# A change to a kernel

A Trainium2 kernel in Tile for eight cores. Each change is traced through the code before it is run; then its result is given, and at the end why.

## The inputs

From the reference program:

~~~python
D_MODEL = 1024
BATCH = 1
SEQ = 128
DEPTH = 4
DEC_BATCH = 1
DEC_SEQ = 512
PAST_LEN = 128
GRID_W = 64
N_MIXERS = 3
N_HEADS = 16
N_KV_HEADS = 4
HEAD_DIM = D_MODEL // N_HEADS
Q_PER_KV = N_HEADS // N_KV_HEADS
QKV_DIM = (N_HEADS + 2 * N_KV_HEADS) * HEAD_DIM
WINDOW = 128
BLOCK = 128
ROPE_THETA = 10000.0
POOL_WINDOWS = (2, 4, 8, 16)
N_POOL_GROUPS = 4
POOL_GROUP_DIM = D_MODEL // N_POOL_GROUPS
N_FFT_GROUPS = 4
FFT_GROUP_DIM = D_MODEL // N_FFT_GROUPS
D_FF = ((8 * D_MODEL // 3 + 127) // 128) * 128
CONV_W = 3
EPS = 1e-6
NEG_INF = -1e30
N_ATTN_LAYERS = (DEPTH + 2) // 3
N_POOL_LAYERS = (DEPTH + 1) // 3
N_FFT_LAYERS = DEPTH // 3
kernel_name = 'hybrid_diffusion_prefix_trunk_step'
_drawn_inputs = setup_float32
def setup_float32(seed: int = 0) -> dict:
    key = jax.random.key(0)
    ks = jax.random.split(key, 24)
    def nrm(k, shape, scale=1.0):
        return jax.random.normal(k, shape, jnp.float32) * scale
    cache_shape = (DEC_BATCH, N_ATTN_LAYERS, PAST_LEN, N_KV_HEADS, HEAD_DIM)
    return {
        'x_prompt': nrm(ks[0], (BATCH, SEQ, D_MODEL)),
        'x_sample': nrm(ks[1], (DEC_BATCH, DEC_SEQ, D_MODEL)),
        'cache_k': nrm(ks[2], cache_shape),
        'cache_v': nrm(ks[3], cache_shape),
        'c': nrm(ks[4], (DEC_BATCH, D_MODEL)),
        'c_ctx': nrm(ks[5], (D_MODEL,)),
        'norm_mix': 1.0 + nrm(ks[6], (DEPTH, D_MODEL), 0.1),
        'norm_ffn': 1.0 + nrm(ks[7], (DEPTH, D_MODEL), 0.1),
        'ada_w': nrm(ks[8], (DEPTH, D_MODEL, 6 * D_MODEL), 0.5 * D_MODEL ** -0.5),
        'ada_b': nrm(ks[9], (DEPTH, 6 * D_MODEL), 0.02),
        'attn_w_qkv': nrm(ks[10], (N_ATTN_LAYERS, D_MODEL, QKV_DIM), D_MODEL ** -0.5),
        'attn_q_norm': 1.0 + nrm(ks[11], (N_ATTN_LAYERS, HEAD_DIM), 0.1),
        'attn_k_norm': 1.0 + nrm(ks[12], (N_ATTN_LAYERS, HEAD_DIM), 0.1),
        'attn_sink': nrm(ks[13], (N_ATTN_LAYERS, N_HEADS)),
        'attn_w_o': nrm(ks[14], (N_ATTN_LAYERS, N_HEADS * HEAD_DIM, D_MODEL), (N_HEADS * HEAD_DIM) ** -0.5),
        'pool_w': nrm(ks[15], (N_POOL_LAYERS, N_POOL_GROUPS, POOL_GROUP_DIM, POOL_GROUP_DIM), POOL_GROUP_DIM ** -0.5),
        'pool_scale': 1.0 + nrm(ks[16], (N_POOL_LAYERS, D_MODEL), 0.1),
        'fnet_w': nrm(ks[17], (N_FFT_LAYERS, D_MODEL, D_MODEL), D_MODEL ** -0.5),
        'ffn_w_in': nrm(ks[18], (DEPTH, D_MODEL, 2 * D_FF), D_MODEL ** -0.5),
        'ffn_conv_w': nrm(ks[19], (DEPTH, CONV_W, 2 * D_FF), CONV_W ** -0.5),
        'ffn_conv_b': nrm(ks[20], (DEPTH, 2 * D_FF), 0.02),
        'ffn_w_out': nrm(ks[21], (DEPTH, D_FF, D_MODEL), D_FF ** -0.5),
    }
def setup_float32(seed=0):
    import zlib
    import numpy as np
    out = dict(_drawn_inputs(seed))
    spreads = {}
    factors = {'cache_k': 3.174, 'attn_q_norm': 8.0, 'attn_sink': 8.0, 'ffn_conv_b': 5.079}
    for name, (base, spread) in spreads.items():
        noise = np.random.default_rng([zlib.crc32(name.encode()), seed]).standard_normal(out[name].shape)
        drawn = base * np.exp(spread * noise) if base else spread * noise
        out[name] = __import__('jax').numpy.asarray(drawn.astype(out[name].dtype))
    for name, factor in factors.items():
        out[name] = (out[name] * factor).astype(out[name].dtype)
    return out
def setup_inputs():
    return {k: jnp.asarray(v).astype(jnp.bfloat16) for k, v in setup_float32(0).items()}
~~~

## The kernel

This version passes the check below. Parts that the changes do not touch are left out, as marked.

~~~python
import math
import numpy as np
import ml_dtypes
from concourse import mybir, bass
M8 = ("core_a", "core_b", "hbm")
ALU = mybir.AluOpType
ACT = mybir.ActivationFunctionType
AX = mybir.AxisListType
BF = mybir.dt.bfloat16
F32 = mybir.dt.float32
I32 = mybir.dt.int32
EPS = 1e-6
P = 128
CH = [(256, 0), (256, 0), (128, 1)]
# ... lines 15 to 31 left out
def _tables():
# ... lines 33 to 45 left out
    rope = np.tile(np.stack([cos, sin], 0).reshape(2, 4, 128, 1, 64), (1, 1, 1, 3, 1))
# ... lines 47 to 80 left out
def kernel(tc, ins, outs):
    nc = tc.nc
    V, S, G, T, SP = nc.vector, nc.scalar, nc.gpsimd, nc.tensor, nc.sync
    groups = [list(range(8))]
    tabs = {k: nc.inline_tensor(v, name="tab_" + k) for k, v in _tables().items()}
# ... lines 86 to 89 left out
    with st:
        st.enter_context(tc.manual_schedule())
        cp = st.enter_context(tc.sbuf_pool(name="const", bufs=1))
        wp = st.enter_context(tc.sbuf_pool(name="wts", bufs=2))
        kp = st.enter_context(tc.sbuf_pool(name="work", bufs=2))
        sp = st.enter_context(tc.sbuf_pool(name="small", bufs=2))
        pp = st.enter_context(tc.psum_pool(name="psum", bufs=1))
        def ps(shape, dt, tag, bufs):
            return pp.tile(shape, dt, name="ps_" + tag, tag=tag, bufs=bufs)
        def after(inst, mark):
            if mark is not None:
                tc.add_manual_dep(inst.ins, mark.ins.name, mybir.DependencyInfo(mybir.DependencyClass.Sync, mybir.DependencyReason.DATA), reason="pace loads")
        def load(out, in_, mark=None):
# ... lines 103 to 109 stand in the diff
        S.dma_start(out=rows[16:40, :], in_=ins["ada_b"].rearrange("l (t p) -> (l t) p", p=P))
        S.dma_start(out=rows[40:44, :], in_=ins["norm_mix"][:, :])
        S.dma_start(out=rows[44:48, :], in_=ins["norm_ffn"][:, :])
        G.dma_start(out=rows[48:49, :], in_=ins["pool_scale"][:, :])
        adaw = {}
# ... lines 115 to 122 stand in the diff
        G.dma_start(out=xin[:, 0:4, :], in_=ins["x_sample"][0].rearrange("(t p) c -> p t c", p=P))
        G.dma_start(out=xin[:, 4, :], in_=ins["x_prompt"][0])
        wqkv = {}
        wo = {}
        def load_qkv(j, mark=None):
            t = wq1 if j == 1 else cp.tile([P, 8, 256], BF, name=f"wqkv{j}")
            src = ins["attn_w_qkv"][j].rearrange("(k p) c -> p k c", p=P)
            load(t[:, :, 0:128], src[:, :, bass.ds(pid * 128, 128)], mark)
            load(t[:, :, 128:192], src[:, :, bass.ds((pid // 2) * 64 + 1024, 64)], mark)
            load(t[:, :, 192:256], src[:, :, bass.ds((pid // 2) * 64 + 1280, 64)], mark)
            wqkv[j] = t
        def load_wo(j, mark=None):
            t = cp.tile([P, 8, P], BF, name=f"wo{j}")
            load(t[:], ins["attn_w_o"][j].rearrange("(k p) c -> p k c", p=P), mark)
# ... lines 137 to 140 left out
        rope = wq1[:].rearrange("p k c -> p (k c)")[:, 0:1536].rearrange("p (a f) -> p a f", a=2)
        identf = cp.tile([P, P], F32, name="identf")
        sink = cp.tile([P, 2, 16], BF, name="sink")
        gqk = cp.tile([P, 2, 2, 64], BF, name="gqk")
        ckin = cp.tile([P, 2, 2, 64], BF, name="ckin")
# ... lines 146 to 155 stand in the diff
                load(ckin[:, j, 0, :].unsqueeze(1), ins["cache_k"][0, j][:, bass.ds(pid // 2, 1), :], mark)
                load(cv[:, j, :].unsqueeze(1), ins["cache_v"][0, j][:, bass.ds(pid // 2, 1), :], mark)
            load(identf[:], tabs["identf"][:, :], mark)
        def load_conv(mark):
            for h in range(2):
                load(cw[12 * h:12 * h + 12, 0:352], ins["ffn_conv_w"].rearrange("l t c -> (l t) c")[:, bass.ds(pid * 352 + 2816 * h, 352)], mark)
                load(cw[24 + 4 * h:28 + 4 * h, 0:352], ins["ffn_conv_b"][:, bass.ds(pid * 352 + 2816 * h, 352)], mark)
# ... lines 163 to 166 left out
        def load_ffn(l, mark=None):
            a = winb[l % 2]
            src = ins["ffn_w_in"][l].rearrange("(k p) c -> p k c", p=P)
# ... lines 170 to 199 left out
        NT = [n // P for n, _ in CH]
        WID = [n + 2 * (n // P) for n, _ in CH]
        Hb = [[cp.tile([P, 8, WID[c] // 2], F32, name=f"H{g}_{c}") for c in range(3)] for g in range(2)]
        Ob = [cp.tile([P, 8, CH[c][0]], BF, name=f"O{c}") for c in range(3)]
        Zb = [cp.tile([P, 8, CH[c][0]], BF, name=f"Z{c}") for c in range(3)]
# ... lines 205 to 210 left out
        def bcast(dst, src, **kw):
            s = cc.sems[sem_i[0]]
            sem_i[0] += 1
            inc = cc.remote_dma_broadcast_einops(dst, src, remote_sem=s, **kw)
# ... lines 215 to 223 stand in the diff
        own = {}
        trig = {}
# ... lines 226 to 232 stand in the diff
                V.tensor_tensor(out=ms[:], in0=pa[:], in1=(ms[:] if h else adab[:, l, :].unsqueeze(2).broadcast_to([P, 6, 2])), op=ALU.add)
            trig[l] = bcast(Mb[:, l], ms[:].rearrange("p t c -> p (t c)"), repeat="R p f -> S p R f")
            yield
        def ada_own(l):
            mv = Mb[:, l].rearrange("p r (t c) -> p (r t) c", c=2).rearrange("p (m j) c -> p m j c", m=6)
            o = cp.tile([P, 6, 2], F32, name=f"own{l}")
            V.tensor_copy(o[:].unsqueeze(2), mv[:, :, bass.ds(pidv, 1), :])
            gs = cp.tile([P, 2, 2], F32, name=f"gs{l}")
            for w in range(2):
                V.scalar_tensor_tensor(out=gs[:, w, :], in0=o[:, 3 * w + 1, :], scalar=1.0, in1=cols[:, 40 + 4 * w + l:41 + 4 * w + l].broadcast_to([P, 2]), op0=ALU.add, op1=ALU.mult)
            sh = cp.tile([P, 2, 8, 2], BF, name=f"sh{l}")
            own[l] = (o, gs, sh)
        def ada_shift(l):
            mv = Mb[:, l].rearrange("p r (t c) -> p (r t) c", c=2).rearrange("p (m j) c -> p m j c", m=6)
            V.tensor_copy(own[l][2][:], mv[:, 0::3, :, :])
        for _ in ada(0):
# ... lines 249 to 259 stand in the diff
            S.activation(out=sq[:], in_=xc[c][:], func=ACT.Square)
            sq0.append(sq)
# ... lines 262 to 268 stand in the diff
        def prep_rope(j):
            g3 = gq8[:, j, :].rearrange("p (h d) -> p h d", h=3)
            V.tensor_copy(g3[:, 0:2, :], gqk[:, j, 0, :].unsqueeze(1).broadcast_to([P, 2, 64]))
            V.tensor_scalar(out=g3[:, 2, :], in0=gqk[:, j, 1, :], scalar1=8.0, scalar2=None, op0=ALU.mult)
            g4 = gq8[:, j, :].rearrange("p (g s e) -> p g s e", s=2, e=16)
            gw = sp.tile([P, 192], BF, name="gw", tag="gw")
            w4 = gw[:].rearrange("p (g s e) -> p g s e", s=2, e=16)
            for s_ in range(2):
                V.tensor_copy(w4[:, :, s_, :], g4[:, :, 1 - s_, :])
            V.tensor_tensor(out=cg[:, j], in0=rope[:, 0].rearrange("p (t f) -> p t f", t=4), in1=gq8[:, j, :].unsqueeze(1).broadcast_to([P, 4, 192]), op=ALU.mult)
            V.tensor_tensor(out=sg_[:, j], in0=rope[:, 1].rearrange("p (t f) -> p t f", t=4), in1=gw[:].unsqueeze(1).broadcast_to([P, 4, 192]), op=ALU.mult)
        sinks = cp.tile([P, 2, 2], F32, name="sinks")
        nsink = cp.tile([P, 2, 2], F32, name="nsink")
        ckT = cp.tile([P, 2, P], BF, name="ckT")
        def prep_attn():
            V.tensor_copy(sinks[:].unsqueeze(2), sink[:].rearrange("p j (k t) -> p j k t", t=2)[:, :, bass.ds(pidv, 1), :])
            V.tensor_scalar(out=nsink[:], in0=sinks[:], scalar1=-1.0, scalar2=None, op0=ALU.mult)
            for j in range(2):
                G.tensor_copy(ckin[:, j, 1, :], ckin[:, j, 0, :])
                pt = ps([P, P], BF, "tp", 1)
                T.transpose(pt[:], ckin[:, j].rearrange("p a d -> p (a d)"), ident[:])
                V.tensor_copy(ckT[:, j, :], pt[:])
        convc = cp.tile([P, 3, 32], F32, name="convc")
        convs = cp.tile([P, 3, 8], F32, name="convs")
        def prep_conv():
            for t in range(3):
                pt = ps([P, 32], BF, "tp", 1)
                T.transpose(pt[:], cw[:, t * P:(t + 1) * P], ident[0:32, 0:32])
                V.tensor_copy(convc[:, t, :], pt[:])
            V.tensor_reduce(out=convs[:], in_=convc[:, :, 0:24].rearrange("p t (g k) -> p t g k", k=3), axis=AX.X, op=ALU.add)
        ffc = {}
        def prep_ffn(l):
            sh = own[l][2]
            pw_ = ps([P, 6, 2], F32, "tp", 1)
            for mt in range(3):
                for h in range(2):
                    for k in range(8):
                        T.matmul(pw_[:, 2 * mt + h, :], lhsT=win[l][:, k, h, mt * P:(mt + 1) * P], rhs=sh[:, 1, k, :], start=(k == 0), stop=(k == 7))
            pad = kp.tile([P, 6, 2], BF, name="pad", tag="pad")
            V.tensor_scalar(out=pad[:], in0=pw_[:], scalar1=-1.0, scalar2=None, op0=ALU.mult)
            cb = kp.tile([P, 6, 2], F32, name="cb", tag="cb")
            cvv = convs[:].rearrange("p t (h l) -> p t h l", h=2)[:, :, :, l].unsqueeze(3).broadcast_to([P, 3, 2, 2])
            cbb = convc[:, :, 24:32].rearrange("p t (h l) -> p t h l", h=2)[:, :, :, l].unsqueeze(3).broadcast_to([P, 3, 2, 2])
            c4 = cb[:].rearrange("p (t h) c -> p t h c", h=2)
            V.tensor_tensor(out=c4, in0=pw_[:].rearrange("p (t h) c -> p t h c", h=2), in1=cvv, op=ALU.mult)
            V.tensor_tensor(out=c4, in0=c4, in1=cbb, op=ALU.add)
            dg = kp.tile([P, 6, 3, P], BF, name="dg", tag="dg", bufs=1)
            for mt in range(3):
                for h in range(2):
                    for i in range(3):
                        q = 12 * h + 3 * l + i
# ... lines 320 to 329 stand in the diff
                V.tensor_copy(b[:], pb[:])
                bias[j, cd] = b
                yield
        Wcs = cp.tile([P, 8, 256], BF, name="Wcs")
        def prep_fft():
            fv = fw[:].rearrange("p (g j) c -> p g j c", j=2)
# ... lines 336 to 342 stand in the diff
                    yield
        fsv = cp.tile([P, 2], F32, name="fsv")
        def prep_fsv(l):
            pv = ps([P, 2], F32, "tp", 1)
            for k in range(8):
                T.matmul(pv[:], lhsT=Wcs[:, k, 0:P], rhs=own[l][2][:, 0, k, :], start=(k == 0), stop=(k == 7))
            yield
            for cd, L in ((0, 512), (1, 128)):
                V.tensor_scalar(out=fsv[:, cd:cd + 1], in0=pv[:, cd:cd + 1], scalar1=math.sqrt(L / 256), scalar2=None, op0=ALU.mult)
        bg = []
        def fill(n):
            while n > 0 and bg:
                try:
                    next(bg[0])
                    n -= 1
                except StopIteration:
                    bg.pop(0)
        def drain():
            while bg:
                fill(1)
# ... lines 363 to 369 left out
        def send_a(l, w, c):
            n, cd = CH[c]
# ... lines 372 to 376 left out
        def send_b(c):
            n, cd = CH[c]
# ... lines 379 to 381 left out
            pq = ps([P, 2], F32, "tp", 1)
# ... lines 383 to 386 left out
            return bcast(Hb[g][c][:], hf[:], repeat="R p f -> S p R f")
        def recv(c):
            n = CH[c][0]
            Hf = cur[c]
            v = sp.tile([P, NT[c]], F32, name="ssv", tag=f"ssv{c}")
            V.tensor_reduce(out=v[:], in_=Hf[:, :, n // 2:].rearrange("p r t -> p t r"), axis=AX.X, op=ALU.add)
            r = sp.tile([P, NT[c]], F32, name="rr", tag=f"rr{c}")
            rsqrt(r[:], v[:], NT[c])
            return Hf[:].bitcast(BF), r
        def add_x(c, psum, gain):
# ... lines 397 to 409 stand in the diff
                self.nt = NT[c]
            def rotate(self):
                j, c, nt = self.j, self.c, self.nt
# ... lines 413 to 419 stand in the diff
                if cd == 1:
                    V.tensor_tensor(out=t1[:, 0, :], in0=qf[:, 0, 0:192], in1=gq8[:, j, :], op=ALU.mult)
                else:
                    t2 = kp.tile([P, nt, 192], BF, name="rt2", tag="rt2", bufs=2)
                    V.tensor_tensor(out=t1[:], in0=qf[:, :, 0:192], in1=cg[:, j, 2 * c:2 * c + nt, :], op=ALU.mult)
                    for i in range(nt):
                        for s_ in range(2):
                            q4 = qf[:, i, 0:192].rearrange("p (g s e) -> p g s e", s=2, e=16)
                            o4 = t2[:, i].rearrange("p (g s e) -> p g s e", s=2, e=16)
                            sn = sg_[:, j, 2 * c + i, :].rearrange("p (g s e) -> p g s e", s=2, e=16)
                            V.tensor_tensor(out=o4[:, :, s_, :], in0=q4[:, :, 1 - s_, :], in1=sn[:, :, s_, :], op=ALU.mult)
# ... lines 431 to 440 left out
            def scale(self):
                c, nt, qk, ri, qf = self.c, self.nt, self.qk, self.ri, self.qf
                for i in range(nt):
                    V.tensor_scalar(out=qk[:, i, 128:256].rearrange("p (a d) -> p a d", a=2), in0=self.t1[:, i, 128:192].unsqueeze(1).broadcast_to([P, 2, 64]), scalar1=ri[:, i, 2:3], scalar2=None, op0=ALU.mult)
                yn = kp.tile([P, nt, 2], F32, name="yn", tag=f"yn{c}")
                V.tensor_scalar(out=yn[:], in0=ri[:, :, 0:2], scalar1=-1.0, scalar2=None, op0=ALU.mult)
                if c == 2:
                    self.kvs = kp.tile([P, 128], BF, name="kvs", tag="kvs")
                    G.tensor_copy(self.kvs[:, 0:64], qk[:, 0, 128:192])
                    G.tensor_copy(self.kvs[:, 64:128], qf[:, 0, 192:256])
                for i in range(nt):
                    vt[2 * c + i] = qf[:, i, 192:256]
# ... lines 453 to 459 stand in the diff
                (V.tensor_copy if i == 0 else S.copy)(t[:], pt[:])
                qkT[2 * c + i] = t
        def at_keys(j, t):
            if t == 4:
                return [(qkT[t][:, 128:256], vt[t], None)]
            keys = []
            for d in (-1, 0, 1):
                if 0 <= t + d < 4:
                    keys.append((qkT[t + d][:, 128:256], vt[t + d], None if d == 0 else (d + 1) // 2))
            keys.append((ckT[:, j, :], cv[:, j, :], None))
            return keys
        att = {}
        os_t = {}
        def at_mm(j, t):
            keys = at_keys(j, t)
            nk = len(keys)
# ... lines 476 to 482 stand in the diff
                        T.matmul(sc[:, a * P:(a + 1) * P], lhsT=ident[:], rhs=masks[:, mk, :], start=False, stop=True)
                scs.append(sc)
# ... lines 485 to 514 stand in the diff
                (V.tensor_copy if h == 0 else S.copy)(pT[:, 0:nk * P], pt[:, 0:nk * P])
                d["pT"].append(pT)
        def at_pv(t):
# ... lines 518 to 524 stand in the diff
            V.tensor_tensor(out=den[:], in0=den[:], in1=es[:], op=ALU.add)
            V.reciprocal(den[:], den[:])
            on = kp.tile([P, P], BF, name="on", tag="on")
            V.tensor_tensor(out=on[:].rearrange("p (h d) -> p h d", h=2), in0=po[:].rearrange("p (h d) -> p h d", h=2), in1=den[:].unsqueeze(2).broadcast_to([P, 2, 64]), op=ALU.mult)
            d["on"] = on
        def at_out(t):
            c, i = (t // 2, t % 2)
            if i == 0:
                os_t[c] = kp.tile([P, CH[c][0]], BF, name="os", tag=f"os{c}")
            pt = ps([P, P], BF, "tp", 1)
            T.transpose(pt[:], att[t]["on"][:], ident[:])
            V.tensor_copy(os_t[c][:, i * P:(i + 1) * P], pt[:])
# ... lines 537 to 552 stand in the diff
            a.scale()
            b.norms()
            qkv_tr(0, a.qk)
            at_mm(j, 0)
# ... lines 557 to 595 stand in the diff
            p = Post(j, 2, qkv_mm(j, 2, H), r)
            yield
            p.rotate()
            p.norms()
            yield
            p.scale()
            qkv_tr(2, p.qk)
            yield
            at_mm(j, 4)
            at_max(j, 4)
            at_exp(4)
            yield
            at_pt(4)
            yield
            at_pv(4)
            bcast(KV[j][:], p.kvs[:], repeat="R p f -> S p R f")
            yield
            at_out(4)
            yield
        def out_p(l, j):
            pm_ = wo_mm(j, 2)
            add_x(2, pm_[:], own[l][0][:, 2, 1:2])
            send_a(l, 1, 2)
            for i_out, off in ((2, 0), (3, 64)):
                SP.dma_start(out=outs[i_out][0, j], in_=KV[j][:].rearrange("p (g b) f -> p g b f", b=2)[:, :, 0, off:off + 64])
            yield
# ... lines 622 to 628 stand in the diff
            if eng == 0:
                S.activation(out=y[:, 0:w], in_=py[:], func=ACT.Copy, scale=r[:, i:i + 1])
# ... lines 631 to 639 stand in the diff
                tin = (0, 1, 2) if c == 0 else (1, 2, 3)
                for a, t in enumerate(tin):
# ... lines 642 to 648 stand in the diff
            else:
                for t in range(4):
                    for s_ in range(2):
                        off = (t * 2 + s_) * 512 + 256 * c
                        T.matmul(po[:], lhsT=ys[t][:, s_ * P:(s_ + 1) * P], rhs=dftL[:, off:off + 256], start=(t == 0 and s_ == 0), stop=(t == 3 and s_ == 1))
            return po
        def fft_shift(l, c):
            cd = CH[c][1]
            if c != 1:
                V.scalar_tensor_tensor(out=xc[c][:, 0:1], in0=fsv[:, cd:cd + 1], scalar=own[l][0][:, 2, cd:cd + 1], in1=xc[c][:, 0:1], op0=ALU.mult, op1=ALU.add)
        MIX = {1: (pool_mm, Wp, 128), 2: (fft_mm, Wcs, 256)}
        def mix_s(l):
            mm, W, w = MIX[l]
# ... lines 662 to 667 left out
            ys = {t: tok_mm(hr[t // 2][0], t % 2, W, w, hr[t // 2][1], t, t % 2) for t in range(4)}
            fill(1)
            for c in range(2):
                po = mm(c, ys)
# ... lines 672 to 676 left out
        def mix_p(l):
            mm, W, w = MIX[l]
# ... lines 679 to 681 left out
            H, r = recv(2)
            ys = {4: tok_mm(H, 0, W, w, r, 4, 0)}
            yield
            po = mm(2, ys)
# ... lines 686 to 692 left out
        acts = [cp.tile([P, 3, CH[c][0]], BF, name=f"act{c}") for c in range(3)]
        def edges(l, cd):
            V.tensor_copy(us[cd][:, :, 0::us[cd].shape[2] - 1], ffc[l][0][:, :, cd:cd + 1].broadcast_to([P, 6, 2]))
        def scale_diag(c):
            H, r = recv(c)
            rh = sp.tile([P, NT[c]], BF, name="rh", tag=f"rh{c}")
            V.tensor_copy(rh[:], r[:])
            rl = sp.tile([P, NT[c]], F32, name="rl", tag=f"rl{c}")
            V.tensor_tensor(out=rl[:], in0=r[:], in1=rh[:], op=ALU.subtract)
            D = kp.tile([P, 2, NT[c], P], BF, name="rD", tag=f"zs{c}", bufs=1)
            for e, sc in enumerate((r, rl)):
                for i in range(NT[c]):
                    V.tensor_scalar(out=D[:, e, i, :], in0=ident[:], scalar1=sc[:, i:i + 1], scalar2=None, op0=ALU.mult)
            return H, D
        class Up:
            def __init__(self, l, c):
                self.l, self.c = l, c
                self.n, self.cd = CH[c]
                self.base = 1 + (256 if c == 1 else 0)
                self.rb = kp.tile([P, self.n], F32, name="rb", tag=f"rb{c}", bufs=1)
                self.late = []
            def diag(self):
                self.D = scale_diag(self.c)[1]
            def evac(self, m, pu):
# ... lines 717 to 729 stand in the diff
                    self.late.append((m, pu))
                    for a in self.late:
                        self.evac(*a)
                else:
                    self.evac(m, pu)
                return i
        def conv(l, c, mt):
# ... lines 737 to 743 stand in the diff
                    T.matmul(pc[:, h, :], lhsT=dg[:, m, i, :], rhs=us[cd][:, m, base - 1 + i:base - 1 + i + n], start=(i == 0), stop=(i == 2))
            sg = kp.tile([P, 256], BF, name="sg", tag="sg", bufs=2)
            S.activation(out=sg[:, 0:n], in_=pc[:, 0, :], func=ACT.Silu, bias=cb[:, 2 * mt, cd:cd + 1])
            V.scalar_tensor_tensor(out=acts[c][:, mt, :], in0=pc[:, 1, :], scalar=cb[:, 2 * mt + 1, cd:cd + 1], in1=sg[:, 0:n], op0=ALU.add, op1=ALU.mult)
        zs_t = {}
        def down(l, c, mo):
# ... lines 750 to 756 stand in the diff
            (S.copy if mo % 2 else V.tensor_copy)(zs_t[c][:, mo, :], pd[:])
            if mo == 7:
# ... lines 759 to 770 stand in the diff
                i = u0.step(m)
                if m == 0 and hook:
                    hook(i)
# ... lines 774 to 784 stand in the diff
                elif m == 5:
                    conv(l, 0, 1)
            drain()
# ... lines 788 to 792 left out
            for mo in range(4):
                down(l, 0, mo)
# ... lines 795 to 801 left out
            if l == 3:
# ... lines 803 to 808 left out
                drain()
# ... lines 810 to 818 left out
            drain()
        def ffn_p(l):
            edges(l, 1)
            u = Up(l, 2)
            u.diag()
            for m in range(6):
                u.step(m)
                yield
            for mt in range(3):
                conv(l, 2, mt)
                yield
            for mo in range(0, 8, 2):
                down(l, 2, mo)
                down(l, 2, mo + 1)
                yield
        def z_p(l):
            zsum(l, 2)
            send_a(l + 1, 0, 2)
            yield
            send_b(2)
            yield
        def store(c):
# ... lines 841 to 847 stand in the diff
                F = Ob[c][:].rearrange("p a b -> p (a b)")[:, i * 1024:(i + 1) * 1024]
                bcast(F.rearrange("p (r f) -> p r f", r=8), ft[:], repeat="R p f -> S p R f")
                dst = outs[1][0, t * P:(t + 1) * P, :] if cd == 0 else outs[0][0]
                SP.dma_start(out=dst, in_=F)
        ada_own(0)
        for c, (n, cd) in enumerate(CH):
            hf = kp.tile([P, WID[c] // 2], F32, name=f"hs{c}", tag=f"hs{c}")
            V.tensor_scalar(out=hf[:].bitcast(BF)[:, 0:n], in0=xc[c][:], scalar1=own[0][1][:, 0, cd:cd + 1], scalar2=None, op0=ALU.mult)
            V.tensor_scalar(out=hf[:, n // 2:], in0=pq0[:, 2 * c:2 * c + NT[c]], scalar1=EPS / 8, scalar2=None, op0=ALU.add)
# ... lines 857 to 884 stand in the diff
            load_ada(2, sent[0])
            yield
# ... lines 887 to 893 stand in the diff
            load_ffn(2, m)
        def late1():
            load_ada(3, sent[0])
            yield
        ffn_s(1, [z_p(0), ada(2), mix_p(1), late1()], [ffn_p(1), prep_fft(), prep_fsv(2)], hk1, lambda: (ada_own(2), ada_shift(2)))
        mix_s(2)
        prep_ffn(2)
        def hk2(m):
            load_ffn(3, m)
        def late2():
            load_qkv(1, sent[0])
# ... lines 905 to 911 stand in the diff
        def last():
            yield from ffn_p(3)
            zsum(3, 2)
# ... lines 915 to 918 stand in the diff
~~~

## The check

Each version is built for the chip and then run in the instruction-level simulator with its race detector on. The run must end, and the outputs must be finite and agree with the reference within bounds. A version can fail by a data race, a semaphore race, a deadlock, NaN or inf, wrong values, a read of memory that it has not written, or a refusal by the build. The simulator fills memory that was never written with NaN and refuses most reads of bytes that still belong to an earlier tile. Tile gives a tile its slot at its first write; tiles of one tag take their slots in the order in which the code first writes them, while other ready work may be reordered; a deadlock over slots is found when the kernel is built.

## Change 1, to the kernel above

~~~diff
--- before.py
+++ after.py
@@ -103,7 +103,6 @@
             after(SP.dma_start(out=out, in_=in_), mark)
         ident = cp.tile([P, P], BF, name="ident")
         rows = cp.tile([64, P], BF, name="rows")
-        V.memset(rows[:], 0.0)
         S.dma_start(out=rows[0:8, :], in_=ins["c"].rearrange("b (k p) -> (b k) p", p=P))
         S.dma_start(out=rows[8:16, :], in_=ins["c_ctx"].rearrange("(k p) -> k p", p=P))
         S.dma_start(out=ident[:], in_=tabs["ident"][:, :])
@@ -115,8 +114,9 @@
         def load_ada(l, mark=None):
             t = wp.tile([P, 8, 768], BF, name="adaw", tag="adaw", bufs=1)
             src = ins["ada_w"][l].rearrange("(k p) c -> p k c", p=P)
-            for h in range(2):
-                load(t[:, 4 * h:4 * h + 4], src[:, 4 * h:4 * h + 4], mark)
+            w = 4 if l else 2
+            for h in range(0, 8, w):
+                load(t[:, h:h + w], src[:, h:h + w], mark)
             adaw[l] = t
         load_ada(0)
         xin = cp.tile([P, 5, P], BF, name="xin")
@@ -146,10 +146,10 @@
         cv = cp.tile([P, 2, 64], BF, name="cv")
         cw = cp.tile([32, 384], BF, name="cw")
         V.memset(cw[:], 0.0)
-        S.dma_start(out=gqk[:, :, 0, :], in_=ins["attn_q_norm"].rearrange("j d -> (j d)").partition_broadcast(P).rearrange("p (j d) -> p j d", j=2))
-        S.dma_start(out=gqk[:, :, 1, :], in_=ins["attn_k_norm"].rearrange("j d -> (j d)").partition_broadcast(P).rearrange("p (j d) -> p j d", j=2))
-        load(rope, tabs["rope"][:, :, :])
         def load_small(mark):
+            load(gqk[:, :, 0, :], ins["attn_q_norm"].rearrange("j d -> (j d)").partition_broadcast(P).rearrange("p (j d) -> p j d", j=2), mark)
+            load(gqk[:, :, 1, :], ins["attn_k_norm"].rearrange("j d -> (j d)").partition_broadcast(P).rearrange("p (j d) -> p j d", j=2), mark)
+            load(rope, tabs["rope"][:, :, :], mark)
             load(masks[:], tabs["masks"][:, :, :], mark)
             load(sink[:], ins["attn_sink"].rearrange("j h -> (j h)").partition_broadcast(P).rearrange("p (j h) -> p j h", j=2), mark)
             for j in range(2):
@@ -215,9 +215,9 @@
             cc.wait_inc(s, inc, acquire=[dst])
             return cc.last_trigger
         pt = ps([P, 64], BF, "tp", 1)
-        T.transpose(pt[:], rows[:], ident[0:64, 0:64])
+        T.transpose(pt[:, 0:49], rows[0:49, :], ident[0:49, 0:49])
         cols = cp.tile([P, 64], F32, name="cols")
-        V.tensor_copy(cols[:], pt[:])
+        V.tensor_copy(cols[:, 0:49], pt[:, 0:49])
         csil = cp.tile([P, 8, 2], BF, name="csil")
         S.activation(out=csil[:].rearrange("p k c -> p c k"), in_=cols[:, 0:16].rearrange("p (c k) -> p c k", c=2), func=ACT.Silu)
         adab = cols[:, 16:40].rearrange("p (l t) -> p l t", l=4)
@@ -226,7 +226,7 @@
         def ada(l):
             ms = sp.tile([P, 6, 2], F32, name="ms", tag="ms")
             for h in range(2):
-                pa = ps([P, 6, 2], F32, "mm", 4)
+                pa = ps([P, 6, 2], F32, "mm", 3)
                 for t in range(6):
                     for k in range(4):
                         T.matmul(pa[:, t, :], lhsT=adaw[l][:, 4 * h + k, t * P:(t + 1) * P], rhs=csil[:, 4 * h + k, :], start=(k == 0), stop=(k == 3))
@@ -249,11 +249,11 @@
             pass
         xc = [cp.tile([P, n], F32, name=f"x{c}") for c, (n, _) in enumerate(CH)]
         sq0 = []
-        pq0 = ps([P, 8], F32, "sc", 3)
+        pq0 = ps([P, 8], F32, "sc", 4)
         for c in range(3):
             for i in range(NT[c]):
                 t = 2 * c + i
-                pt = ps([P, P], BF, "mm", 4)
+                pt = ps([P, P], BF, "mm", 3)
                 T.transpose(pt[:], xin[:, t, :], ident[:])
                 (V.tensor_copy if i == 0 else S.copy)(xc[c][:, i * P:(i + 1) * P], pt[:])
             sq = kp.tile([P, CH[c][0]], BF, name=f"sq{c}", tag=f"sq{c}")
@@ -262,7 +262,6 @@
         for c in range(3):
             for i in range(NT[c]):
                 T.matmul(pq0[:, 2 * c + i:2 * c + i + 1], lhsT=sq0[c][:, i * P:(i + 1) * P], rhs=ones[:], start=True, stop=True)
-        load_small(trig[0])
         gq8 = cp.tile([P, 2, 192], BF, name="gq8")
         cg = cp.tile([P, 2, 4, 192], BF, name="cg")
         sg_ = cp.tile([P, 2, 4, 192], BF, name="sg_")
@@ -320,10 +319,10 @@
                         V.tensor_scalar(out=dg[:, 2 * mt + h, i, :], in0=ident[:], scalar1=convc[:, mt, q:q + 1], scalar2=None, op0=ALU.mult)
             ffc[l] = (pad, cb, dg)
         bias = {}
-        def prep_bias(l, j):
+        def prep_bias(l, j, conds=(0, 1)):
             sh = own[l][2]
-            for cd in range(2):
-                pb = ps([P, 256], F32, "sc", 3)
+            for cd in conds:
+                pb = ps([P, 256], F32, "sc", 4)
                 for k in range(8):
                     T.matmul(pb[:], lhsT=sh[:, 0, k, cd:cd + 1].broadcast_to([P, P]), rhs=wqkv[j][:, k, :], start=(k == 0), stop=(k == 7))
                 b = kp.tile([P, 256], F32, name="qb", tag=f"rb{cd}", bufs=1)
@@ -336,7 +335,7 @@
             wv = Wcs[:].rearrange("p (g t) c -> p g t c", t=2)
             for ct in range(2):
                 for s_ in range(2):
-                    pf = ps([P, 4, P], F32, "sc", 3)
+                    pf = ps([P, 4, P], F32, "sc", 4)
                     for jt in range(2):
                         T.matmul(pf[:], lhsT=dftD[:, jt, s_, ct * P:(ct + 1) * P], rhs=fv[:, :, jt, :], start=(jt == 0), stop=(jt == 1))
                     V.tensor_copy(wv[:, :, ct, s_ * P:(s_ + 1) * P], pf[:])
@@ -397,13 +396,11 @@
             V.scalar_tensor_tensor(out=xc[c][:], in0=psum, scalar=gain, in1=xc[c][:], op0=ALU.mult, op1=ALU.add)
         qkT, vt, ys = {}, {}, {}
         def qkv_mm(j, c, H):
-            pqs = []
+            pq = ps([P, NT[c], 256], F32, "mm", 3)
             for i in range(NT[c]):
-                pq = ps([P, 256], F32, "mm", 4)
                 for k in range(8):
-                    T.matmul(pq[:], lhsT=H[:, k, i * P:(i + 1) * P], rhs=wqkv[j][:, k, :], start=(k == 0), stop=(k == 7))
-                pqs.append(pq)
-            return pqs
+                    T.matmul(pq[:, i, :], lhsT=H[:, k, i * P:(i + 1) * P], rhs=wqkv[j][:, k, :], start=(k == 0), stop=(k == 7))
+            return pq
         class Post:
             def __init__(self, j, c, pqs, r):
                 self.j, self.c, self.pqs, self.r = j, c, pqs, r
@@ -413,7 +410,7 @@
                 cd = CH[c][1]
                 self.qf = qf = kp.tile([P, nt, 256], BF, name="qf", tag=f"qf{nt}", bufs=2)
                 for i in range(nt):
-                    V.scalar_tensor_tensor(out=qf[:, i, :], in0=self.pqs[i][:], scalar=self.r[:, i:i + 1], in1=bias[j, cd][:], op0=ALU.mult, op1=ALU.add)
+                    V.scalar_tensor_tensor(out=qf[:, i, :], in0=self.pqs[:, i, :], scalar=self.r[:, i:i + 1], in1=bias[j, cd][:], op0=ALU.mult, op1=ALU.add)
                 self.sq = kp.tile([P, nt, 192], F32, name="qsq", tag=("zs0" if c == 0 else "zs1" if c == 1 else "zs2"), bufs=1)
                 S.activation(out=self.sq[:], in_=qf[:, :, 0:192], func=ACT.Square)
                 self.t1 = t1 = kp.tile([P, nt, 192], BF, name="rt1", tag="rt1", bufs=2)
@@ -453,7 +450,7 @@
                     ys[2 * c + i] = (ri[:, i, 0:2], yn[:, i, :])
         def qkv_tr(c, qk):
             for i in range(NT[c]):
-                pt = ps([P, 256], BF, "mm", 4)
+                pt = ps([P, 256], BF, "mm", 3)
                 T.transpose(pt[:, 0:128], qk[:, i, 0:128], ident[:])
                 T.transpose(pt[:, 128:256], qk[:, i, 128:256], ident[:])
                 t = kp.tile([P, 256], BF, name="qkT", tag=f"qkT{2 * c + i}", bufs=1)
@@ -476,7 +473,7 @@
             scs = []
             for h in range(2):
                 hs = slice(64 * h, 64 * h + 64)
-                sc = ps([P, nk * P], F32, "sc", 3)
+                sc = ps([P, nk * P], F32, "sc", 4)
                 for a, (kt, _, mk) in enumerate(keys):
                     T.matmul(sc[:, a * P:(a + 1) * P], lhsT=qkT[t][hs, 0:128], rhs=kt[hs, :], start=True, stop=(mk is None))
                     if mk is not None:
@@ -485,30 +482,27 @@
             att[t] = dict(keys=keys, scs=scs)
         def at_max(j, t):
             d = att[t]
+            nk = len(d["keys"])
             mx = sp.tile([P, 2], F32, name="mx", tag="mx")
-            for h in range(2):
-                V.tensor_reduce(out=mx[:, h:h + 1], in_=d["scs"][h][:], axis=AX.X, op=ALU.max)
-            d["nm"] = nm = sp.tile([P, 2], F32, name="nm", tag="nm", bufs=3)
-            V.tensor_tensor(out=nm[:], in0=mx[:], in1=ys[t][1], op=ALU.mult)
-            V.tensor_tensor(out=nm[:], in0=nm[:], in1=nsink[:, j, :], op=ALU.min)
+            nm = sp.tile([P, 2], F32, name="nm", tag="nm", bufs=3)
             d["es"] = es = sp.tile([P, 2], F32, name="es", tag="es", bufs=3)
-            V.tensor_tensor(out=es[:], in0=sinks[:, j, :], in1=nm[:], op=ALU.add)
-        def at_exp(t):
-            d = att[t]
-            nk = len(d["keys"])
             d["den"] = den = sp.tile([P, 2], F32, name="den", tag="den", bufs=3)
             d["prs"] = []
             for h in range(2):
+                V.tensor_reduce(out=mx[:, h:h + 1], in_=d["scs"][h][:], axis=AX.X, op=ALU.max)
+                V.scalar_tensor_tensor(out=nm[:, h:h + 1], in0=mx[:, h:h + 1], scalar=ys[t][1][:, h:h + 1], in1=nsink[:, j, h:h + 1], op0=ALU.mult, op1=ALU.min)
                 pr = kp.tile([P, 512], BF, name="pr", tag="pr", bufs=4)
-                S.activation(out=pr[:, 0:nk * P], in_=d["scs"][h][:], func=ACT.Exp, bias=d["nm"][:, h:h + 1], scale=ys[t][0][:, h:h + 1], accum_out=den[:, h:h + 1])
+                S.activation(out=pr[:, 0:nk * P], in_=d["scs"][h][:], func=ACT.Exp, bias=nm[:, h:h + 1], scale=ys[t][0][:, h:h + 1], accum_out=den[:, h:h + 1])
                 d["prs"].append(pr)
-            S.activation(out=d["es"][:], in_=d["es"][:], func=ACT.Exp)
+            V.tensor_tensor(out=es[:], in0=sinks[:, j, :], in1=nm[:], op=ALU.add)
+        def at_exp(t):
+            S.activation(out=att[t]["es"][:], in_=att[t]["es"][:], func=ACT.Exp)
         def at_pt(t):
             d = att[t]
             nk = len(d["keys"])
             d["pT"] = []
             for h in range(2):
-                pt = ps([P, 512], BF, "mm", 4)
+                pt = ps([P, 512], BF, "mm", 3)
                 for a in range(nk):
                     T.transpose(pt[:, a * P:(a + 1) * P], d["prs"][h][:, a * P:(a + 1) * P], ident[:])
                 pT = kp.tile([P, 512], BF, name="pT", tag="pT", bufs=3)
@@ -518,7 +512,7 @@
             d = att[t]
             nk = len(d["keys"])
             den, es = d["den"], d["es"]
-            po = ps([P, P], F32, "mm", 4)
+            po = ps([P, P], F32, "mm", 3)
             for h in range(2):
                 for a, (_, vv, _m) in enumerate(d["keys"]):
                     T.matmul(po[:, 64 * h:64 * h + 64], lhsT=d["pT"][h][:, a * P:(a + 1) * P], rhs=vv, start=(a == 0), stop=(a == nk - 1))
@@ -537,16 +531,18 @@
             if i == NT[c] - 1:
                 bcast(Ob[c][:], os_t[c][:], repeat="R p f -> S p R f")
         def wo_mm(j, c):
-            pm_ = ps([P, CH[c][0]], F32, "mm", 4)
+            pm_ = ps([P, CH[c][0]], F32, "mm", 3)
             for k in range(8):
                 T.matmul(pm_[:], lhsT=wo[j][:, k, :], rhs=Ob[c][:, k, :], start=(k == 0), stop=(k == 7))
             return pm_
-        def attn_s(l, j):
+        def attn_s(l, j, hook=None):
             g = own[l][0][:, 2, 0:1]
             H0, r0 = recv(0)
             H1, r1 = recv(1)
             a = Post(j, 0, qkv_mm(j, 0, H0), r0)
             b = Post(j, 1, qkv_mm(j, 1, H1), r1)
+            if hook:
+                hook()
             a.rotate()
             a.norms()
             b.rotate()
@@ -557,39 +553,38 @@
             b.scale()
             at_max(j, 0)
             at_exp(0)
+            if j == 1:
+                fill(2)
             qkv_tr(1, b.qk)
             at_mm(j, 1)
             at_max(j, 1)
+            at_exp(1)
             at_pt(0)
-            at_exp(1)
             at_mm(j, 2)
             at_pv(0)
             at_max(j, 2)
+            at_exp(2)
             at_pt(1)
-            at_exp(2)
             at_out(0)
             at_mm(j, 3)
             at_pv(1)
             at_max(j, 3)
+            at_exp(3)
             at_pt(2)
-            at_exp(3)
             at_out(1)
             at_pv(2)
             at_pt(3)
             at_out(2)
-            fill(1)
             at_pv(3)
+            at_out(3)
             pa = wo_mm(j, 0)
-            at_out(3)
             add_x(0, pa[:], g)
             send_a(l, 1, 0)
-            fill(2)
+            fill(1)
             send_b(0)
-            fill(3)
             pb = wo_mm(j, 1)
             add_x(1, pb[:], g)
             send_a(l, 1, 1)
-            fill(2)
             send_b(1)
         def attn_p(j):
             H, r = recv(2)
@@ -622,7 +617,7 @@
             send_b(2)
             yield
         def tok_mm(H, i, W, w, r, t, eng):
-            py = ps([P, w], F32, "mm", 4)
+            py = ps([P, w], F32, *MS[t % 2])
             for k in range(8):
                 T.matmul(py[:], lhsT=H[:, k, i * P:(i + 1) * P], rhs=W[:, k, :], start=(k == 0), stop=(k == 7))
             y = kp.tile([P, 256], BF, name="y", tag=f"y{t}", bufs=1)
@@ -631,9 +626,10 @@
             else:
                 V.tensor_scalar(out=y[:, 0:w], in0=py[:], scalar1=r[:, i:i + 1], scalar2=None, op0=ALU.mult)
             return y
+        MS = (("mm", 3), ("sc", 4))
         gp = cp.tile([P, 2], F32, name="gp")
         def pool_mm(c, ys):
-            po = ps([P, CH[c][0]], F32, "mm", 4)
+            po = ps([P, CH[c][0]], F32, "mm", 3)
             if c == 2:
                 T.matmul(po[:], lhsT=ys[4][:, 0:P], rhs=pm[:, 2048:2176], start=True, stop=True)
             else:
@@ -642,7 +638,7 @@
                     T.matmul(po[:], lhsT=ys[t][:, 0:P], rhs=pm[:, 512 * t + 256 * c:512 * t + 256 * c + 256], start=(a == 0), stop=(a == 2))
             return po
         def fft_mm(c, ys):
-            po = ps([P, CH[c][0]], F32, "mm", 4)
+            po = ps([P, CH[c][0]], F32, "mm", 3)
             if c == 2:
                 for s_ in range(2):
                     T.matmul(po[:], lhsT=ys[4][:, s_ * P:(s_ + 1) * P], rhs=dftL[:, 4096 + 128 * s_:4224 + 128 * s_], start=(s_ == 0), stop=(s_ == 1))
@@ -717,13 +713,13 @@
                 V.tensor_tensor(out=us[self.cd][:, m, self.base:self.base + self.n], in0=pu[:], in1=self.rb[:], op=ALU.mult)
             def step(self, m):
                 H = cur[self.c][:].bitcast(BF)
-                pu = ps([P, self.n], F32, "mm", 4)
+                pu = ps([P, self.n], F32, *MS[m % 2])
                 for k in range(8):
                     i = T.matmul(pu[:], lhsT=win[self.l][:, k, m % 2, (m // 2) * P:(m // 2 + 1) * P], rhs=H[:, k, 0:self.n], start=(k == 0), stop=(k == 7))
                 if m < 1:
                     self.late.append((m, pu))
                 elif m == 1:
-                    pr = ps([P, self.n], F32, "sc", 3)
+                    pr = ps([P, self.n], F32, "mm", 3)
                     for e in range(2):
                         T.matmul(pr[:], lhsT=onesb[:], rhs=self.D[:, e].rearrange("p t q -> p (t q)"), start=(e == 0), stop=(e == 1))
                     S.copy(self.rb[:], pr[:])
@@ -737,7 +733,7 @@
             n, cd = CH[c]
             base = 1 + (256 if c == 1 else 0)
             pad, cb, dg = ffc[l]
-            pc = ps([P, 2, n], F32, "sc", 3)
+            pc = ps([P, 2, n], F32, "sc", 4)
             for h in range(2):
                 m = 2 * mt + h
                 for i in range(3):
@@ -750,7 +746,7 @@
             n, cd = CH[c]
             if mo == 0:
                 zs_t[c] = kp.tile([P, 8, n], BF, name="zs", tag=f"zs{c}", bufs=1)
-            pd = ps([P, n], F32, "mm", 4)
+            pd = ps([P, n], F32, *MS[mo % 2])
             for kk in range(3):
                 kpn = P if kk < 2 else 96
                 T.matmul(pd[:], lhsT=wout[l][0:kpn, kk, mo * P:(mo + 1) * P], rhs=acts[c][0:kpn, kk, :], start=(kk == 0), stop=(kk == 2))
@@ -759,12 +755,11 @@
                 bcast(Zb[c][:], zs_t[c][:], rearrange="R p S f -> S p R f")
         def zsum(l, c):
             n, cd = CH[c]
-            pz = ps([P, n], F32, "mm", 4)
+            pz = ps([P, n], F32, "mm", 3)
             for k in range(8):
                 T.matmul(pz[:], lhsT=ident[:], rhs=Zb[c][:, k, :], start=(k == 0), stop=(k == 7))
             add_x(c, pz[:], own[l][0][:, 5, cd:cd + 1])
         def ffn_s(l, up_bg, tail_bg, hook=None, mid=None):
-            edges(l, 0)
             u0, u1 = Up(l, 0), Up(l, 1)
             u0.diag()
             for m in range(6):
@@ -774,11 +769,13 @@
                 if m == 2:
                     u1.diag()
                     bg.extend(up_bg)
-                if m > 2:
+                if m > 1:
                     fill(1)
             for m in range(6):
                 u1.step(m)
-                if m in (1, 3, 5):
+                if m == 2:
+                    edges(l, 0)
+                if m < 5:
                     fill(1)
                 if m == 3:
                     conv(l, 0, 0)
@@ -841,7 +838,7 @@
             cd = CH[c][1]
             for i in range(NT[c]):
                 t = 2 * c + i
-                pt = ps([P, P], F32, "mm", 4)
+                pt = ps([P, P], F32, "mm", 3)
                 T.transpose(pt[:], xc[c][:, i * P:(i + 1) * P], identf[:])
                 ft = kp.tile([P, P], BF, name="ft", tag="ft")
                 (V.tensor_copy if i == 0 else S.copy)(ft[:], pt[:])
@@ -857,28 +854,34 @@
             gen[c] ^= 1
             cur[c] = Hb[0][c]
             mk = bcast(Hb[0][c][:], hf[:], repeat="R p f -> S p R f")
+            if c == 0:
+                first = mk
         ada_shift(0)
-        for _ in prep_bias(0, 0):
+        for _ in prep_bias(0, 0, (0,)):
             pass
-        prep_rope(0)
+        load_small(first)
         load_wo(0, mk)
         load_conv(mk)
         load_ffn(0, mk)
         load_ada(1, mk)
         load_pool(mk)
         load_fft(mk)
-        prep_attn()
+        def mid_qkv():
+            prep_rope(0)
+            for _ in prep_bias(0, 0, (1,)):
+                pass
+            prep_attn()
+        ap = attn_p(0)
+        bg.append(ap)
+        attn_s(0, 0, mid_qkv)
+        bg.clear()
+        prep_conv()
+        prep_ffn(0)
         def prep0():
-            prep_conv()
-            yield
             prep_pool()
+            yield
             prep_rope(1)
             yield
-            prep_ffn(0)
-            yield
-        bg.extend([attn_p(0), prep0()])
-        attn_s(0, 0)
-        drain()
         def hk0(m):
             load_ffn(1, m)
         def ld0():
@@ -887,7 +890,7 @@
         def out_p0():
             yield from out_p(0, 0)
             sent[0] = None
-        ffn_s(0, [out_p(0, 0), ada(1)], [ffn_p(0)], hk0, lambda: ((ada_own(1), ada_shift(1)), load_ada(2, mk)))
+        ffn_s(0, [ap, ada(1), prep0(), out_p(0, 0)], [ffn_p(0)], hk0, lambda: ((ada_own(1), ada_shift(1)), load_ada(2, mk)))
         mix_s(1)
         prep_ffn(1)
         def hk1(m):
@@ -905,7 +908,7 @@
             load_wo(1, sent[0])
             yield
         ffn_s(2, [z_p(1), ada(3), mix_p(2), late2()], [ffn_p(2), prep_bias(3, 1)], hk2, lambda: (ada_own(3), ada_shift(3)))
-        bg.extend([z_p(2), attn_p(1)])
+        bg.append(z_p(2))
         attn_s(3, 1)
         drain()
         prep_ffn(3)
@@ -915,4 +918,4 @@
             yield
             store(2)
             yield
-        ffn_s(3, [out_p(3, 1)], [last()])
+        ffn_s(3, [attn_p(1), out_p(3, 1)], [last()])
~~~

### Trace

1. The hunks, in order.
 - `rows` loses its memset; `load_ada` splits layer 0 into four DMAs; `gqk` and `rope` loads move into `load_small(mark)`.
 - The first transpose narrows to 49 rows and `cols[:, 0:49]`.
 - PSUM tag `mm` goes from 4 to 3 banks, `sc` from 3 to 4, `tp` stays 1.
 - `load_small(trig[0])` becomes `load_small(first)`, later in the code; `prep_bias` gains `conds`.
 - `qkv_mm` uses one `[P, NT, 256]` tile, and `rotate` reads `self.pqs[:, i, :]`.
 - `at_max` absorbs the two main Exps; `at_exp` keeps the sink Exp.
 - `attn_s` gains `hook` and fewer fills; `tok_mm`, `Up.step` and `down` alternate tags through `MS`; `pr` in `Up.step` moves to `mm`.
 - `edges(l, 0)` moves into the u1 loop, and fill counts change.
 - The driver moves `prep_rope`, the second bias and `prep_attn` into the hook, and carries `ap = attn_p(0)` over into `ffn_s(0)`. Layer 3's `attn_p(1)` moves into `ffn_s(3)`.

2. Is an unwritten byte of `rows` read? The DMAs write 0:8, 8:16, 16:40, 40:44, 44:48 and 48:49, which is exactly 49 rows. The transpose reads `rows[0:49, :]` and `ident[0:49, 0:49]`. The copy takes 49 columns. Printed readers of `cols` use 0:16, 16:40 and `40 + 4 * w + l`, at most column 47. The Trainium skill's PSUM page says an odd count of 2-byte transposed elements zeroes the half-word after the last: that is element 49 of `pt`, inside the 64-wide tile and not read. Closed.

3. PSUM total: 3 + 4 + 1 = 8 banks. `pq` at NT = 2 is 2 × 256 × 4 = 2048 bytes, one bank. The two groups share it: i = 0 finishes k = 7 before i = 1 issues `start`. The PSUM page says `first_mm` clears bits and not data over the bank, and matmuls land in issue order, so half 0 keeps its sum. `rotate` comes after all sixteen matmuls in the code, and Tile serializes same-bank pairs of different engines, so no collision follows.

4. Moved loads: who writes `gqk`, `rope`, `sink`, `ckin`, `masks` before the first read? `load_small(first)` stands before `attn_s(0, 0, mid_qkv)`. The hook calls `prep_rope(0)` and `prep_attn()`; `masks` are read in `at_mm`, after the hook. `first` is the trigger of the c = 0 broadcast, which needs `hf` and none of these loads, so no cycle. `rope` aliases `wq1`; `prep_rope(1)` runs in `prep0` in `ffn_s(0)`, and `load_qkv(1)` only in `late2` of layer 2. Order kept.

5. Biases live in tags `rb0` and `rb1` with `bufs=1`, shared with `Up.rb`. Does a late `rotate` of the prompt meet a taken slot? In layer 0, `bias[0, 1]` is written in the hook (`conds` (1,)). `ap` reads it in `p.rotate()`. `attn_s` with j = 0 reaches one `fill(1)`, so `ap` stops at its first yield, holding `pq`. `bg.clear()` drops only the list entry, and `ffn_s(0)` gets the same generator. At m = 2 of u0, `bg.extend(up_bg)` and `fill(1)` run `rotate`. `Up(l, 1).rb` takes `rb1` at its first write, u1 step 1, which is later. In layer 3 `attn_p(1)` starts at m = 2 and rotates at m = 3, again before u1. `rb0` is rewritten at u0 step 1, after `a.rotate` and `b.rotate`. No tile is lost.

6. Held `mm` slots in layer 0: is there a deadlock with three? From `ap`'s first yield `pq` is held. Then `wo_mm(0, 1)` takes a second slot, freed by `add_x`. u0 step 0 takes an `mm` slot and keeps `pu0` in `late`. Step 1 takes `sc`, then `pr` takes `mm`. Live: `pq`, `pu0`, `pr` = 3 of 3. `S.copy(self.rb, pr)` then frees `pr`, and the evacuations free `pu0`. Step 2 needs one `mm` slot and has it, and then `fill(1)` rotates and frees `pq`. Would a strict rotation fail? Numbering `pq` n, `pr` would be n + 3 and want `pq`'s slot, whose reader stands later on Vector: a cycle. But Tile allocates from a free pool, and `wo_mm`'s slot is free by then. It closes with no slot to spare.

7. `sc` and `mm` inside `attn_s`. Start: `a.pqs` and `b.pqs` hold two `mm`; the hook uses `sc` and `tp`; `rotate` frees both before `qkv_tr`. `at_mm` takes two `sc` per t, and the next `at_mm` follows the previous `at_max`, which now contains the last reader, so four cover it. With j = 1, `fill(2)` runs `z_p(2)` to both yields: `zsum` in one `mm`, `send_a`, `send_b`. Closed.

8. Softmax arithmetic. Old: `mx * ys[t][1]`, then min with `nsink`. New: the same per h, with scalar `ys[t][1][:, h:h + 1]`, an fp32 `[P, 1]`. `pr` has 4 slots: t = 0, 1 fill them, `at_pt(0)` reads before `at_max(2)`, and `at_pt(1)` before `at_max(3)`. `den` and `es` have 3: `at_pv(0)` precedes `at_max(2)`, `at_pv(1)` precedes `at_max(3)`. `es` is formed after both `nm` columns, and `at_exp` follows each `at_max`, also for t = 4. Same values.

9. `edges(l, 0)` at u1 m = 2 writes the two end columns of `us[0]`. The evacuations write 1 to 512. The first reader is `conv(l, 0, 0)` at m = 3, and `m == 2` precedes it. `ffc[0]` comes from `prep_ffn(0)`, after `prep_conv()` and `ada_shift(0)`. Held.

10. Does every generator end in time? Layer 0's `up_bg` is `ap`, `ada(1)`, `prep0()`, `out_p`, in order; fills number 4 in u0 and 5 in u1, and `drain()` finishes the rest, `send_b(2)` included, before `ffn_p` in the tail calls `recv(2)`. `ada(1)` ends before `mid` if `mid` follows the drain; those lines are left out and not altered. Layer 3 drains `attn_p(1)` and `out_p` likewise. The prompt's qsq tag `zs2` is not wanted by `scale_diag(2)` until then.

11. Broadcasts across cores: each `bcast` takes its own semaphore, in the same code order on all cores. `Ob[2]` is next written by layer 3, then by `store(2)`, which follows a `zsum` needing every core's `down`, itself after its `wo_mm`. No overwrite before a read.

12. Weighing: the riskiest new access is `pr` in `mm` while `pq` and `pu0` are held. `add_x(1, pb[:], g)`, which releases the third slot before it, closes that under free-pool allocation. No other step left a fault, so the forecast is that the version passes, with slot pressure as the residual risk.

Verdict before the run: it passes the check (chance of passing: 82 in 100).

### Result

The version passed the check.

## Why change 1 passed

A near version deadlocked:

~~~text
concourse.bass_interp.DeadlockException: Deadlock detected!
Tile ps_mm_385 (needed by I-386, InstMatmult from kernel.py::403) is waiting for a slot of tag 'mm' of pool 'psum' (bufs=3); all of that tag's slots are held by ps_mm_358, ps_mm_367, ps_mm_376.
If the tiles on a line above must be live at the same time, raise bufs= for their tag or give some of them another tag.
Core 0, ins I-387, InstMatmult from kernel.py::403 deadlocked waiting for instruction I-386, InstMatmult from kernel.py::403 to start in instruction I-387
Core 0, ins I-388, InstMatmult from kernel.py::403 deadlocked waiting for instruction I-387, InstMatmult from kernel.py::403 to start in instruction I-388
[cut]
~~~

From that version to this one:

~~~diff
--- before.py
+++ after.py
@@ -397,11 +397,9 @@
         qkT, vt, ys = {}, {}, {}
         def qkv_mm(j, c, H):
-            pqs = []
+            pq = ps([P, NT[c], 256], F32, "mm", 3)
             for i in range(NT[c]):
-                pq = ps([P, 256], F32, "mm", 3)
                 for k in range(8):
-                    T.matmul(pq[:], lhsT=H[:, k, i * P:(i + 1) * P], rhs=wqkv[j][:, k, :], start=(k == 0), stop=(k == 7))
-                pqs.append(pq)
-            return pqs
+                    T.matmul(pq[:, i, :], lhsT=H[:, k, i * P:(i + 1) * P], rhs=wqkv[j][:, k, :], start=(k == 0), stop=(k == 7))
+            return pq
         class Post:
             def __init__(self, j, c, pqs, r):
@@ -413,5 +411,5 @@
                 self.qf = qf = kp.tile([P, nt, 256], BF, name="qf", tag=f"qf{nt}", bufs=2)
                 for i in range(nt):
-                    V.scalar_tensor_tensor(out=qf[:, i, :], in0=self.pqs[i][:], scalar=self.r[:, i:i + 1], in1=bias[j, cd][:], op0=ALU.mult, op1=ALU.add)
+                    V.scalar_tensor_tensor(out=qf[:, i, :], in0=self.pqs[:, i, :], scalar=self.r[:, i:i + 1], in1=bias[j, cd][:], op0=ALU.mult, op1=ALU.add)
                 self.sq = kp.tile([P, nt, 192], F32, name="qsq", tag=("zs0" if c == 0 else "zs1" if c == 1 else "zs2"), bufs=1)
                 S.activation(out=self.sq[:], in_=qf[:, :, 0:192], func=ACT.Square)
@@ -620,5 +618,5 @@
             yield
         def tok_mm(H, i, W, w, r, t, eng):
-            py = ps([P, w], F32, "mm", 3)
+            py = ps([P, w], F32, *MS[t % 2])
             for k in range(8):
                 T.matmul(py[:], lhsT=H[:, k, i * P:(i + 1) * P], rhs=W[:, k, :], start=(k == 0), stop=(k == 7))
@@ -629,4 +627,5 @@
                 V.tensor_scalar(out=y[:, 0:w], in0=py[:], scalar1=r[:, i:i + 1], scalar2=None, op0=ALU.mult)
             return y
+        MS = (("mm", 3), ("sc", 4))
         gp = cp.tile([P, 2], F32, name="gp")
         def pool_mm(c, ys):
@@ -702,5 +701,4 @@
                     V.tensor_scalar(out=D[:, e, i, :], in0=ident[:], scalar1=sc[:, i:i + 1], scalar2=None, op0=ALU.mult)
             return H, D
-        MS = (("mm", 3), ("sc", 4))
         class Up:
             def __init__(self, l, c):
~~~

The place most easily broken is the start of `attn_s`. `a = Post(j, 0, qkv_mm(j, 0, H0), r0)` and `b = Post(j, 1, ...)` both fill PSUM before `a.rotate()`. In layer 0 `hook()` also stands between.

The tag `mm` now has 3 slots. The line that keeps it right is `pq = ps([P, NT[c], 256], F32, "mm", 3)`, one 2048-byte bank per chunk, so two tiles are live.

The near version wrote `pq = ps([P, 256], F32, "mm", 3)` inside the loop over `NT[c]`: two tiles per chunk, four in all. The message fits. `ps_mm_358`, `ps_mm_367` and `ps_mm_376` hold the slots and `ps_mm_385` waits; the names step by 9, which fits one tile and its eight matmuls.

The cycle is likely this; the message does not name the releasing side. The slots are freed by the `rotate` reads on Vector. Those stand behind the hook's Vector copies of `pb` and `pt`, whose matmuls and transposes stand behind I-386 on TensorE.

The rule comes from the message: tiles of a tag that must be live together need that many slots. The kernel before the change had 4 `mm` slots and no hook. Sharing the bank is sound: by the PSUM page `first_mm` clears bits and not data, and the first half is complete by then.

On a chip. No chip run of this version is shown, and a pass in the simulator leaves that open.

The trace in hindsight. The forecast was right. Step 7 decided it: "`a.pqs` and `b.pqs` hold two `mm`; the hook uses `sc` and `tp`". It did not say that a third and fourth tile would close a cycle through the hook, and step 12 ranked `pr` in `Up.step` as riskier. Step 3 closed the shared bank. Step 10 rested on left-out lines for the place of `mid`, and step 6 on allocation from a free pool. The result settles the slot pressure in step 6 and the order doubted in step 10 for the simulator; a strict rotation of slots was not run.

To carry over. When a change takes a slot from a PSUM tag, count the tiles written before their first releasing read, and check whether work inserted in between puts that read behind matmuls queued after the waiting tile.
